# A change to a kernel

A Trainium2 kernel in Tile. Each change is traced through the code before it is run; then its result is given, and at the end why.

## The inputs

From the reference program:

~~~python
D_MODEL = 2048
BATCH = 1
SEQ = 256
DEPTH = 1
MEM_LEN = 256
D_MIX = 2 * D_MODEL
GM_WIDTH = D_MODEL // 2 * 2 // 2 * 2 // 2
GM_WIDTH = D_MIX // 2
GM_GROUPS = 4
GM_CHUNK = 128
SSM_WIDTH = D_MIX - GM_WIDTH
SSM_HEADDIM = 64
SSM_HEADS = SSM_WIDTH // SSM_HEADDIM
SSM_GROUPS = 8
SSM_STATE = 128
SSM_CONV = 4
SSM_CHUNK = 128
SSM_CONV_CH = SSM_WIDTH + 2 * SSM_GROUPS * SSM_STATE
IN_COLS = 2 * GM_WIDTH + SSM_WIDTH + SSM_CONV_CH + SSM_HEADS
XA_HEADS = 4
XA_HEADDIM = D_MODEL // XA_HEADS
D_FF = 5632
EPS = 1e-6
kernel_name = "hybrid_gmlp_ssd_macaron_memxattn"
_drawn_inputs = setup_inputs
def setup_inputs(seed: int = 0) -> dict:
    key = jax.random.key(seed)
    ks = jax.random.split(key, 32)
    f32 = jnp.float32
    def nrm(k, shape, scale):
        return jax.random.normal(k, shape, f32) * scale
    def gain(k, shape):
        return 1.0 + 0.1 * jax.random.normal(k, shape, f32)
    L = DEPTH
    dt0 = jnp.exp(jax.random.uniform(ks[12], (L, SSM_HEADS), f32) * (np.log(0.1) - np.log(0.001)) + np.log(0.001))
    dt_bias = dt0 + jnp.log(-jnp.expm1(-dt0))
    return {
        "x": nrm(ks[0], (BATCH, SEQ, D_MODEL), 1.0),
        "mem": nrm(ks[1], (BATCH, MEM_LEN, D_MODEL), 1.0),
        "ffn1_norm": gain(ks[2], (L, D_MODEL)),
        "ffn1_w_gu": nrm(ks[3], (L, D_MODEL, 2 * D_FF), D_MODEL ** -0.5),
        "ffn1_w_down": nrm(ks[4], (L, D_FF, D_MODEL), D_FF ** -0.5),
        "mix_norm": gain(ks[5], (L, D_MODEL)),
        "w_in": nrm(ks[6], (L, D_MODEL, IN_COLS), D_MODEL ** -0.5),
        "gm_v_norm": gain(ks[7], (L, GM_WIDTH)),
        "gm_w_s": nrm(ks[8], (L, GM_GROUPS, GM_CHUNK, GM_CHUNK), GM_CHUNK ** -0.5),
        "gm_b_s": gain(ks[9], (L, GM_GROUPS, GM_CHUNK)),
        "ssm_conv_w": nrm(ks[10], (L, SSM_CONV, SSM_CONV_CH), SSM_CONV ** -0.5),
        "ssm_conv_b": nrm(ks[11], (L, SSM_CONV_CH), 0.02),
        "ssm_dt_bias": dt_bias,
        "ssm_a_log": jnp.log(jax.random.uniform(ks[13], (L, SSM_HEADS), f32, 1.0, 16.0)),
        "ssm_d": gain(ks[14], (L, SSM_HEADS)),
        "ssm_norm": gain(ks[15], (L, SSM_WIDTH)),
        "w_out": nrm(ks[16], (L, D_MIX, D_MODEL), D_MIX ** -0.5),
        "xa_norm": gain(ks[17], (L, D_MODEL)),
        "mem_norm": gain(ks[18], (L, D_MODEL)),
        "xa_w_q": nrm(ks[19], (L, D_MODEL, D_MODEL), D_MODEL ** -0.5),
        "xa_w_kv": nrm(ks[20], (L, D_MODEL, 2 * D_MODEL), D_MODEL ** -0.5),
        "xa_w_o": nrm(ks[21], (L, D_MODEL, D_MODEL), D_MODEL ** -0.5),
        "ffn2_norm": gain(ks[22], (L, D_MODEL)),
        "ffn2_w_gu": nrm(ks[23], (L, D_MODEL, 2 * D_FF), D_MODEL ** -0.5),
        "ffn2_w_down": nrm(ks[24], (L, D_FF, D_MODEL), D_FF ** -0.5),
        "final_norm": gain(ks[25], (D_MODEL,)),
    }
def setup_inputs(seed=0):
    import zlib
    import numpy as np
    out = dict(_drawn_inputs(seed))
    spreads = {}
    factors = {'ssm_conv_b': 3.972, 'xa_norm': 7.312, 'mem_norm': 5.096, 'ffn2_norm': 6.719}
    for name, (base, spread) in spreads.items():
        noise = np.random.default_rng([zlib.crc32(name.encode()), seed]).standard_normal(out[name].shape)
        drawn = base * np.exp(spread * noise) if base else spread * noise
        out[name] = __import__('jax').numpy.asarray(drawn.astype(out[name].dtype))
    for name, factor in factors.items():
        out[name] = (out[name] * factor).astype(out[name].dtype)
    return out
~~~

## The kernel

This version passes the check below. Parts that the changes do not touch are left out, as marked.

~~~python
from contextlib import ExitStack
import concourse.bass as bass
import concourse.tile as tile
from concourse import mybir
from concourse.masks import make_identity
from concourse._compat import with_exitstack
F32 = mybir.dt.float32
F32R = mybir.dt.float32r
U16 = mybir.dt.uint16
AF = mybir.ActivationFunctionType
ALU = mybir.AluOpType
AX = mybir.AxisListType
PSUM = bass.MemoryType.PSUM
DRAM = bass.MemoryType.DRAM
P = 128
D = 2048
S = 256
NT = S // P
DFF = 5632
GM = 2048
SSM = 2048
HEADS = 32
HD = 64
GROUPS = 8
REP = HEADS // GROUPS
CONV = 4
XH = 4
XD = D // XH
EPS = 1e-6
BIG = 3.0e38
NC = 512
KG = 4
KP = 2
LOG1P_TERMS = 9
C_FFN1, C_MIX, C_SSM, C_XA, C_MEM, C_FFN2 = (16 * i for i in range(6))
C_CW = 96
C_CB = C_CW + 128
C_GB = C_CB + 32
N_COLS = C_GB + 4
@with_exitstack
def hybrid_layer(ctx: ExitStack, tc: tile.TileContext, x, xt, mem, memt, w_gu1, w_dn1, w_in, w_s, w_out,
                 w_q, w_kv, w_o, w_gu2, w_dn2, cols, rows, gm_vn, fin, out):
    nc = tc.nc
    const = ctx.enter_context(tc.tile_pool(name="const", bufs=1))
    wraw = ctx.enter_context(tc.tile_pool(name="wraw", bufs=3))
    whigh = ctx.enter_context(tc.tile_pool(name="whigh", bufs=3))
    wlow = ctx.enter_context(tc.tile_pool(name="wlow", bufs=2))
    wsum = ctx.enter_context(tc.tile_pool(name="wsum", bufs=1))
    wshigh = ctx.enter_context(tc.tile_pool(name="wshigh", bufs=1))
    wslow = ctx.enter_context(tc.tile_pool(name="wslow", bufs=1))
    big = ctx.enter_context(tc.tile_pool(name="big", bufs=12))
    tmp = ctx.enter_context(tc.tile_pool(name="tmp", bufs=7))
    small = ctx.enter_context(tc.tile_pool(name="small", bufs=2))
    mm = ctx.enter_context(tc.tile_pool(name="mm", bufs=8, space=PSUM))
    dram = ctx.enter_context(tc.tile_pool(name="dram", bufs=1, space=DRAM))
    steps, put_off = [0], []
    def pe(ins):
        return tc.keep_in_program_order(ins)
    def matmul(out, lhsT, rhs, start=False, stop=False):
        return pe(nc.tensor.matmul(out, lhsT=lhsT, rhs=rhs, start=start, stop=stop))
    def transpose(out, in_, identity):
        return pe(nc.tensor.transpose(out=out, in_=in_, identity=identity))
    def later(fn, by=1, bankless=False):
        put_off.append((steps[0] + by, len(put_off), fn, bankless))
    def step(shut=False, of=1):
        steps[0] += of
        for job in sorted(put_off, key=lambda j: j[:2]):
            if job[0] <= steps[0] and (job[3] or not shut):
                put_off.remove(job)
                job[2]()
    def slot(shape, dtype, name):
        return big.tile(shape, dtype, name=name, tag="slot")
    def half_k(dtype, name):
        return tmp.tile([P, NC], dtype, name=name, tag="t2k")
    def side(name):
        return mm.tile([P, NC], F32, name=name, tag="bank")
    h = [const.tile([P, NT, NC], F32, name=f"h{n}") for n in range(4)]
    x_v = x.rearrange("(t p) d -> p t d", p=P)
    def x_load(i, queue=nc.sync):
        c = i * KP * P
        queue.dma_start(out=h[c // NC][:, :, c % NC:c % NC + KP * P], in_=x_v[:, :, c:c + KP * P])
    def turned_load(w, i, queue, to=None):
        to = half_k(F32, "turned").rearrange("p (k s) -> p k s", k=KP) if to is None else to
        queue.dma_start(out=to, in_=w[i * KP * P:(i + 1) * KP * P, :].rearrange("(k p) s -> p k s", p=P))
        return to
    x_turned = {0: turned_load(xt, 0, nc.scalar)}
    col = const.tile([P, N_COLS], F32, name="col")
    nc.sync.dma_start(out=col[:, :C_MIX], in_=cols[:, :C_MIX])
    x_turned[2] = turned_load(xt, 2, nc.scalar)
    warm = const.tile([P, 1], F32, name="warm")
    nc.vector.memset(warm, 0.0)
    nc.scalar.activation(warm, warm, AF.Silu)
    rowb = const.tile([P, 3, HEADS], F32, name="rowb")
    ident = const.tile([P, P], F32, name="ident")
    make_identity(nc, ident)
    ones = const.tile([P, P], F32, name="ones")
    nc.gpsimd.memset(ones, 1.0)
    neghalf = const.tile([P, NT], F32, name="neghalf")
    nc.gpsimd.memset(neghalf, -0.5)
    pair = const.tile([2 * HEADS, HEADS], F32, name="pair")
    nc.gpsimd.tensor_tensor(out=pair, in0=ident[:2 * HEADS, :HEADS], in1=ident[:2 * HEADS, HEADS:2 * HEADS], op=ALU.add)
    PLAIN = {(0, 0): 0, (0, 1): 1, (1, 0): 2, (1, 1): 3}
    FOR_SUMS = {(0, 0): 0, (1, 0): 1, (1, 1): 2, (0, 1): 3}
    def behind(instructions):
        order = ExitStack()
        for ins in instructions:
            order.enter_context(tc.issue_after(ins))
        return order
    last_load = []
    def from_dram(lined=True, **kw):
        with behind(last_load if lined and planned else ()):
            ins = nc.sync.dma_start(**kw).ins
        if lined:
            last_load[:] = [ins]
    def load(w, r0, cs, at, fine=False):
        raw = wraw.tile([P, 2 * KP, NC], F32, name="raw")
# ... lines 117 to 134 left out
    ready, planned = {}, []
    def plan(w, r0, cs, kinds, order=None):
        for i in order or range(len(kinds)):
            planned.append((w, r0 + i * KP * P, cs, FOR_SUMS if kinds[i] == "S" else PLAIN))
    def weights(w, r0, cs, at):
        key = id(w), r0, cs
        raw = ready.pop(key) if key in ready else load(w, r0, cs, at)
        if planned and planned[0][0] is w and planned[0][1:3] == (r0, cs):
            planned.pop(0)
            for item in planned[:2]:
                if (id(item[0]), *item[1:3]) not in ready:
                    ready[id(item[0]), item[1], item[2]] = load(*item)
        return raw
    last_cast = []
    def high(pool, x, n):
        t = pool.tile([P, 2 * KP, NC], F32R, name="hi")
        with behind(last_cast):
            last_cast[:] = [nc.scalar.copy(out=t[:, :n], in_=x[:, :n]).ins]
        return t
    last_split = []
    def split_op(**kw):
        with behind(last_split):
            last_split[:] = [nc.vector.tensor_tensor(**kw).ins]
    def low(pool, x, hi, n):
        t = pool.tile([P, 2 * KP, NC], F32R, name="lo")
        split_op(out=t[:, :n], in0=x[:, :n], in1=hi[:, :n].bitcast(F32), op=ALU.subtract)
        return t
    def split(raw, fine=False):
        if not fine:
            hi = high(whigh, raw, 2 * KP)
            return hi, low(wlow, raw, hi, 2 * KP)
        hi = whigh.tile([P, 2 * KP, NC], F32R, name="hi")
        lo = wlow.tile([P, 2 * KP, NC], F32R, name="lo")
        for b in range(2 * KP):
            nc.scalar.copy(out=hi[:, b], in_=raw[:, b])
            split_op(out=lo[:, b], in0=raw[:, b], in1=hi[:, b].bitcast(F32), op=ALU.subtract)
        return hi, lo
    def split_sums(raw):
        t = wsum.tile([P, 4, NC], F32, name="sum")
        split_op(out=t[:, 0:2], in0=raw[:, 0:3:2], in1=raw[:, 3:4].broadcast_to([P, 2, NC]), op=ALU.add)
        split_op(out=t[:, 2], in0=t[:, 0], in1=raw[:, 2], op=ALU.add)
        split_op(out=t[:, 3], in0=t[:, 2], in1=raw[:, 1], op=ALU.add)
        hi = high(whigh, raw, 3)
        lo = low(wlow, raw, hi, 3)
        thi = high(wshigh, t, 4)
        tlo = low(wslow, t, thi, 4)
        return [(hi[:, i], lo[:, i]) for i in range(3)] + [(thi[:, i], tlo[:, i]) for i in range(4)]
    def proj_tok(w, r0, xts, cs, evac, kts=D // P):
        n = kts // KP
        ps = {}
        for i in range(n):
            hi, lo = split(weights(w, r0 + i * KP * P, cs, PLAIN))
            order = [(t, k) for k in range(KP) for t in range(NT)]
            if i in (0, n - 1):
                order.sort()
            for t, k in order:
                if t not in ps:
                    ps[t] = [side("acc") for _ in range(2)]
                kt = i * KP + k
                xt = xts[kt // KG][:, kt % KG, :]
                xh, xl = xt[:, t * P:(t + 1) * P], xt[:, S + t * P:S + (t + 1) * P]
                first, last = kt == 0, kt == n * KP - 1
                for j in range(2):
                    matmul(ps[t][j], xh, hi[:, 2 * k + j], start=first)
                    matmul(ps[t][j], xh, lo[:, 2 * k + j])
                for j in range(2):
                    matmul(ps[t][j], xl, hi[:, 2 * k + j], stop=last)
                if last:
                    evac(t, ps[t])
            step()
    SOWN = {"m2": (2, 1), "m3": (7, 2), "m4": (3, 6)}
    SHARED = {"m1": (0, 0), "m6": (6, 5), "m5": (5, 3), "m7": (4, 4)}
    HOME = {(0, 0): "m2", (0, 1): "m3", (1, 0): "m4", (1, 1): "c11"}
    def tokens(x, k, t=None):
        f, n = (0, NT) if t is None else (t, 1)
        if len(x.shape) == 4:
            return tuple(x[:, i, 2 * k + f:2 * k + f + n].rearrange("p f s -> p (f s)") for i in range(2))
        return tuple(x[:, k, i * S + f * P:i * S + (f + n) * P] for i in range(2))
    def proj_sum(w, r0, xps, kinds, cs, mid, evac, order=None, fine=0, by_token=False):
        n = len(kinds)
        order = list(range(n)) if order is None else order
        s_at = [m for m, i in enumerate(order) if kinds[i] == "S"]
        c_at = [m for m, i in enumerate(order) if kinds[i] == "C"]
        banks = {}
        def product(name, pairs, stop):
            start = name not in banks
            if start:
                banks[name] = side("acc")
            seq = [x for ah, al, bh, bl in pairs for x in ((ah, bh), (ah, bl), (al, bh))]
            for m, (a, b) in enumerate(seq):
                matmul(banks[name], a, b, start=start and m == 0, stop=stop and m == len(seq) - 1)
# ... lines 226 to 276 left out
    def proj_feat(w, xts, n0):
        ps = {}
        n = D // P // (2 * KP)
        for i in range(n):
            raw = wraw.tile([P, 2 * KP, NC], F32, name="raw")
            from_dram(out=raw, in_=w[2 * i * KP * P:2 * (i + 1) * KP * P, n0:n0 + NC].rearrange(
                "(k p) n -> p k n", p=P))
            hi, lo = split(raw)
            order = [(k, c) for k in range(2 * KP) for c in range(4)]
            if i in (0, n - 1):
                order.sort(key=lambda kc: kc[1])
            for a in range(0, len(order), 4):
                for w_part in (hi, lo):
                    for k, c in order[a:a + 4]:
                        kt = 2 * i * KP + k
                        if c not in ps:
                            ps[c] = side("acc")
                        xt = xts[kt // KG][:, kt % KG, :]
                        w_kc = w_part[:, k, c * P:(c + 1) * P]
                        if w_part is hi:
# ... lines 297 to 300 left out
        return [ps[c] for c in range(4)]
    def sum_sq(ss, src):
        junk = half_k(F32, "junk")
        return nc.scalar.activation(junk, src, AF.Square, accum_out=ss)
    def rstd_of(ss, name):
        n = ss.shape[1]
        r = small.tile([P, n], F32, name=f"rstd_{name}", bufs=1)
        ms = small.tile([P, n], F32, name="ms")
        nc.vector.tensor_reduce(out=ms, in_=ss, axis=AX.X, op=ALU.add)
        nc.vector.tensor_scalar(out=ms, in0=ms, scalar1=1.0 / D, scalar2=EPS, op0=ALU.mult, op1=ALU.add)
        nc.gpsimd.tensor_tensor(out=r, in0=ms, in1=neghalf[:, :n], op=ALU.pow)
        return r
    def write_planes(srcs, n=NC):
        planes = dram.tile([len(srcs) * P, 2, n], U16, name="planes", tag="planes", bufs=4)
        for t, src in enumerate(srcs):
            halves = tmp.tile([P, 2 * n], U16, name="halves", tag="t2k")
            nc.scalar.copy(out=halves.rearrange("p (b n) -> p b n", b=2),
                           in_=src.bitcast(U16).rearrange("p (n b) -> p b n", b=2))
            nc.gpsimd.dma_start(out=planes[t * P:(t + 1) * P].rearrange("p b n -> p (b n)"), in_=halves)
        return planes
    def read_turned(to, planes, c0, n, lined=False):
        from_dram(lined, out=to, in_=planes[:, :, c0:c0 + n].rearrange("s b n -> (s b) n"), transpose=True)
    def turn_over(srcs, by, put, lined=False):
        planes = write_planes(srcs)
        def fetch(q, by):
            to = half_k(F32, "turned")
            read_turned(to.bitcast(U16).rearrange("p (k s) -> p k s", k=KP), planes, q * P, KP * P, lined)
            later(lambda: put(to.rearrange("p (k s) -> p k s", k=KP), q), by=by[1], bankless=True)
        for q in (0, 2):
            at = by[q] if isinstance(by, dict) else by
            later(lambda q=q, at=at: fetch(q, at), by=at[0] + (0 if lined else q / 4), bankless=True)
    def in_turn(src, last, op, c0=None):
        if not src.tensor.name.startswith("turned") or c0 is not None and c0 < C_MIX:
            return op()
        with behind(last):
            ins = op()
        last[:] = [ins.ins]
        return ins
    def to_operand(srcs, dst, q, c0=None, of=None):
        of = q if of is None else of
        if isinstance(srcs, list):
            ps = side("tpose").rearrange("p (k s) -> p k s", k=2)
            for k in range(2):
                for t in range(NT):
                    transpose(out=ps[:, k, t * P:(t + 1) * P],
                              in_=srcs[t][:, (of + k) * P:(of + k + 1) * P], identity=ident)
        else:
            ps = srcs
        if c0 is None:
            hi = in_turn(ps, last_cast, lambda: nc.scalar.copy(out=dst[:, q:q + 2, :S], in_=ps))
            lo = in_turn(ps, last_split, lambda: nc.vector.tensor_tensor(
                out=dst[:, q:q + 2, S:], in0=ps, in1=dst[:, q:q + 2, :S].bitcast(F32), op=ALU.subtract))
        else:
            scs = [col[:, c0 + of + k:c0 + of + k + 1] for k in range(2)]
            for k in range(2):
                hi = in_turn(ps, last_cast, lambda k=k: nc.scalar.activation(
# ... lines 357 to 361 left out
        return hi.ins, lo.ins
    def operand_later(srcs, to, name, c0=None, by=1):
        def half(q):
            if q == 0:
                to.append(slot([P, KG, 2 * S], F32R, name))
            return to_operand(srcs, to[at], q, c0)
        at = len(to) + sum(1 for o in owed if o is to)
        owed.append(to)
        def first():
            owed.remove(to)
            assert len(to) == at
            half(0)
            later(lambda: half(2), by=0)
        later(first, by)
    def operand_turned(srcs, to, name, c0=None, by=(1, 4), lined=False):
        at = len(to) + sum(1 for o in owed if o is to)
        owed.append(to)
        def put(src, q):
            if q == 0:
                owed.remove(to)
                assert len(to) == at
                to.append(slot([P, KG, 2 * S], F32R, name))
            to_operand(src, to[at], q, c0)
        turn_over(srcs, by, put, lined)
    owed = []
    class Pieces(dict):
        def __init__(self, kinds, name, donor=None):
            self.kinds, self.name, self.half, self.made, self.donor = kinds, name, None, {}, donor
            self.due = 0
        def add(self, srcs, q, c0):
            return self.put(len(self), srcs, q, c0)
        def home(self, at):
# ... lines 394 to 404 left out
            return dst
        def put(self, at, srcs, q, c0):
            dst = self.home(at)
            if self.kinds[at] == "C":
# ... lines 409 to 417 left out
            self.made[at] = self.sums(dst, ps, None if c0 is None else c0 + q)
        def sums(self, dst, ps, c0=None):
            in_sbuf = ps.tensor.name.startswith("turned")
            if not in_sbuf or c0 is not None:
# ... lines 422 to 426 left out
            else:
                for k in range(2):
                    in_turn(ps, last_cast, lambda k=k: nc.scalar.activation(
                        a[:, 2 * k:2 * k + 2], ps[:, 2 * k:2 * k + 2], AF.Copy, scale=col[:, c0 + k:c0 + k + 1]), c0)
            b = half_k(F32, "forms").rearrange("p (f s) -> p f s", f=4)
            in_turn(ps, last_split, lambda: nc.vector.tensor_tensor(
                out=b[:, 0:2], in0=a[:, 1:2].broadcast_to([P, 2, P]), in1=a[:, 0:4:3], op=ALU.subtract), c0)
            nc.vector.tensor_tensor(out=b[:, 2], in0=a[:, 0], in1=b[:, 1], op=ALU.subtract)
            nc.vector.tensor_tensor(out=b[:, 3], in0=a[:, 2], in1=b[:, 2], op=ALU.subtract)
            for x, f0, f1 in ((a, 0, 4), (b, 4, 8)):
                hi = in_turn(x, last_cast, lambda: nc.scalar.copy(out=dst[:, 0, f0:f1], in_=x))
                lo = nc.vector.tensor_tensor(out=dst[:, 1, f0:f1], in0=x, in1=dst[:, 0, f0:f1].bitcast(F32),
                                             op=ALU.subtract)
            return hi.ins, lo.ins
        def turn_later(self, srcs, by, c0=None, at=None, lined=False):
            if at is None:
                at = self.due
                self.due += 2
            turn_over(srcs, by, lambda to, q: self.put(at + q // 2, to, q, c0), lined)
        def later(self, srcs, c0=None, by=1):
            for q in (0, 2):
                later(lambda q=q: self.add(srcs, q, c0), by)
    class Normed:
        def __init__(self, name, c0, kinds=None, bys=None, stats_by=3):
            self.bys, self.stats_by = bys, stats_by
            self.name, self.c0 = name, c0
            self.xts = [] if kinds is None else Pieces(kinds, f"xp_{name}")
            self.ss = small.tile([P, NT, 4], F32, name=f"ss_{name}", bufs=1)
        def chunk(self, n, by=1):
            srcs = [h[n][:, t, :] for t in range(NT)]
            if n < 2 and not isinstance(self.xts, Pieces):
                operand_turned(srcs, self.xts, f"xt_{self.name}{n}", self.c0 + n * KG, (2.5 + 1.5 * n, 2.5))
                self.stats(n)
            elif n < 2 and self.name == "ffn2":
                self.xts.turn_later(srcs, {0: (5 + n, 0.9), 2: (7 + n / 2, 2.5)}, self.c0 + n * KG, 2 * n, lined=True)
                later(lambda: self.stats(n), self.stats_by)
            elif n < 2 and self.name == "xa":
                self.xts.turn_later(srcs, (5 + 1.5 * n, 1.5), self.c0 + n * KG, 2 * n, lined=True)
                later(lambda: self.stats(n), self.stats_by)
            elif isinstance(self.xts, Pieces):
                for i in (2 * n, 2 * n + 1):
                    later(lambda i=i: self.xts.put(i, srcs, i % 2 * KP, self.c0 + n * KG),
                          self.bys.get(i, by))
                later(lambda: self.stats(n), self.stats_by)
            else:
                operand_later(srcs, self.xts, f"xt_{self.name}{n}", self.c0 + n * KG, by)
                self.stats(n)
        def stats(self, n):
            for t in range(NT):
                sum_sq(self.ss[:, t, n:n + 1], h[n][:, t, :])
            if n == 3:
                self.rstd = rstd_of(self.ss, self.name)
    def axpy(y, a, x):
        return nc.vector.scalar_tensor_tensor(out=y, in0=x, scalar=a, in1=y, op0=ALU.mult, op1=ALU.add)
    def parts_of(banks):
        m1, m6, m5, m7 = banks
        a, z, y, y2 = (half_k(F32, "part") for _ in range(4))
        nc.scalar.copy(out=a, in_=m1)
        total(z, m6, a, ALU.subtract)
        total(y, m5, z)
        total(z, m7, z)
        total(y2, m7, y)
        return a, y, z, y2
    def add_sum(w, r0, xps, kinds, order, scale, done=None, each=None, by_token=False):
        for n in (0, 2):
            def mid(banks):
                m1, m6, m5, m7 = banks
                a, v, y = (half_k(F32, "part") for _ in range(3))
                nc.scalar.copy(out=a, in_=m1)
                total(v, m6, a, ALU.subtract)
                axpy(h[n][:, 0, :], scale, a)
                total(y, m5, v)
                total(v, m7, v)
                axpy(h[n + 1][:, 0, :], scale, y)
                total(y, m7, y)
                axpy(h[n][:, 1, :], -scale, v)
                axpy(h[n + 1][:, 1, :], scale, y)
            def evac(t, j, ps):
                ins = axpy(h[n + j][:, t, :], scale, ps)
                if each is not None:
                    each(n + j, t, ins)
            proj_sum(w, r0, xps, kinds[n // 2], (n * NC, (n + 1) * NC), mid, evac, order,
                     by_token=by_token and n == 2)
            if done is not None:
                done(n)
                done(n + 1)
    def total(out, a, b, op=ALU.add):
        nc.vector.tensor_tensor(out=out, in0=a, in1=b, op=op)
    GU_KINDS, GU_ORDER = "CSCSCSCC", [0, 2, 1, 4, 3, 6, 5, 7]
    FIRST_KINDS, FIRST = "CCCCCSCC", [0, 2, 4, 6, 1, 3, 5, 7]
    DN_KINDS = {5: ("CCSCSCSCCC", None), 6: ("CCCCSCCSCCSS", [0, 1, 4, 2, 7, 3, 5, 10, 6, 11, 8, 9])}
    def ffn(nrm, w_gu, w_dn, done=None, each=None, fine=0, by_token=False):
        for c_from, c_to in ((0, 5), (5, 11)):
            kinds, turn = DN_KINDS[c_to - c_from]
            hts = Pieces(kinds, "hid", nrm.xts)
            for c in range(c_from, c_to):
                m = {}
                gs = []
                def mid(banks):
                    m["m1"], m["y"], m["z"], m["y2"] = parts_of(banks)
                def evac(t, j, ps):
                    g, u = (m["z"], m["y2"]) if t else (m["m1"], m["y"])
                    if j == 0:
                        total(g, ps, g, ALU.subtract if t else ALU.add)
                        nc.scalar.activation(g, g, AF.Silu, scale=nrm.rstd[:, t:t + 1])
                        return
                    total(u, ps, u)
                    nc.vector.scalar_tensor_tensor(out=g, in0=u, scalar=nrm.rstd[:, t:t + 1], in1=g,
                                                   op0=ALU.mult, op1=ALU.mult)
                    gs.append(g)
# ... lines 537 to 544 left out
    BYS = {4: 1, 6: 1.5, 5: 2.5, 7: 3}
    n1 = Normed("ffn1", C_FFN1, GU_KINDS)
    def first_load(i, fine=False):
        ready[id(w_gu1), i * KP * P, (0, DFF)] = load(w_gu1, i * KP * P, (0, DFF), PLAIN, fine)
# ... lines 549 to 552 left out
    def x_operand(i, then=None):
        n1.xts.put(i, x_turned.pop(i), i % 2 * KP, n1.c0 + i // 2 * KG)
        if then is not None:
            x_turned[then] = turned_load(xt, then, nc.sync)
    def h_fetch(n):
        with behind(last_split):
            nc.vector.memset(h[n][:, :, 0:NC:KP * P], 0.0)
        for i in (2 * n, 2 * n + 1):
            x_load(i, nc.gpsimd)
    idle = h[3][:, 0, :S]
    nc.vector.memset(idle, 0.0)
    def keep_busy(n):
        ps = side("idle")
        for i in range(n):
            matmul(ps[:, :S], idle[:, :P], idle, start=True, stop=True)
    keep_busy(5)
    x_operand(0)
    for i, then, by in ((2, 6, 0.5), (4, 1, 1), (6, 3, 2), (1, 5, 3), (3, 7, 4), (5, None, 5), (7, None, 6)):
# ... lines 571 to 575 left out
    def late_loads():
        with behind(n1.xts.made[7]):
            nc.vector.memset(col[:, C_MIX:], 0.0)
            nc.vector.memset(rowb, 0.0)
        nc.gpsimd.dma_start(out=col[:, C_MIX:], in_=cols[:, C_MIX:])
        nc.gpsimd.dma_start(out=rowb, in_=rows.rearrange("(o r) h -> o r h", o=1).broadcast_to([P, 3, HEADS]))
    later(late_loads, by=12)
    nx = Normed("mix", C_MIX)
    ffn(n1, w_gu1, w_dn1, nx.chunk, fine=3)
    misc = wsum.tile([P, 4, NC], F32, name="sum").rearrange("p a n -> p (a n)")
# ... lines 586 to 588 left out
    misc2 = wshigh.tile([P, 4, NC], F32, name="hi").rearrange("p a n -> p (a n)")
# ... lines 590 to 595 left out
    U0, V0, Z0, X0, B0, DT0 = 0, GM, 2 * GM, 2 * GM + SSM, 2 * GM + 2 * SSM, 2 * GM + 2 * SSM + 2048
    rstd = nx.rstd
    def spread_rstd():
        rb_ps = side("rb")
        for t in range(NT):
            diag = half_k(F32, "diag")
            nc.vector.tensor_scalar(out=diag[:, :P], in0=ident, scalar1=rstd[:, t:t + 1], scalar2=None, op0=ALU.mult)
            matmul(rb_ps[:, t * P:(t + 1) * P], ones, diag[:, :P], start=True, stop=True)
        nc.scalar.copy(out=rstd_b, in_=rb_ps[:, :S])
    later(spread_rstd, by=3)
    PAD = CONV - 1
# ... lines 607 to 610 left out
    def gather(ps):
        xis = []
        for q in range(2):
            low_terms = half_k(F32, "lows").rearrange("p (c s) -> p c s", c=2)
            for i in range(2):
                xi = xin[turn[0] % len(xin)]
                turn[0] += 1
                nc.scalar.copy(out=low_terms[:, i], in_=ps[2 * q + i][:, S:])
                nc.vector.tensor_tensor(out=xi[:, PAD:], in0=ps[2 * q + i][:, :S], in1=low_terms[:, i], op=ALU.add)
                xis.append(xi)
        return xis
    def conv_silu(xi, ct, out_):
        nc.vector.tensor_tensor(out=xi[:, PAD:], in0=xi[:, PAD:], in1=rstd_b, op=ALU.mult)
        acc = half_k(F32, "cacc")[:, :S]
        for k in range(CONV):
            wk = col[:, C_CW + k * 32 + ct:C_CW + k * 32 + ct + 1]
            if k == 0:
                nc.scalar.activation(acc, xi[:, :S], AF.Copy, scale=wk)
            else:
                nc.vector.scalar_tensor_tensor(out=acc, in0=xi[:, k:k + S], scalar=wk, in1=acc,
                                               op0=ALU.mult, op1=ALU.add)
        nc.scalar.activation(out_, acc, AF.Silu, bias=col[:, C_CB + ct:C_CB + ct + 1])
    raw_dt = wraw.tile([P, KG, NC], F32, name="raw")
    raw_dt = raw_dt[:, 0, :].rearrange("p (k h) -> p k h", h=HEADS)
    nc.sync.dma_start(out=raw_dt, in_=w_in[:, DT0:DT0 + HEADS].rearrange("(k p) h -> p k h", p=P))
    def raw_dts():
        wd = whigh.tile([P, 2 * KP, NC], F32R, name="hi").rearrange("p a n -> p (a n)")[:, :2 * NC]
        wd = wd.rearrange("p (k h) -> p k h", h=2 * HEADS)
        nc.scalar.copy(out=wd[:, :, :HEADS], in_=raw_dt)
        nc.vector.tensor_tensor(out=wd[:, :, HEADS:], in0=raw_dt, in1=wd[:, :, :HEADS].bitcast(F32), op=ALU.subtract)
        pdt = side("dt")
        for k in range(D // P):
            matmul(pdt[:2 * HEADS, :], wd[:, k, :], nx.xts[k // KG][:, k % KG, :],
                   start=(k == 0), stop=(k == D // P - 1))
        dtf = half_k(F32, "dtf")
        nc.scalar.copy(out=dtf[:2 * HEADS, :], in_=pdt[:2 * HEADS, :])
        later(lambda: make_dt(dtf))
    def make_dt(dtf):
# ... lines 649 to 656 left out
        sp = [small.tile([P, NT, HEADS], F32, name=f"sp{i}", bufs=1) for i in range(3)]
        ex = small.tile([P, NT + 1, HEADS], F32, name="ex", bufs=1)
# ... lines 659 to 661 left out
        nc.scalar.activation(ex, ex, AF.Exp, scale=-1.0)
# ... lines 663 to 679 left out
    dt = small.tile([P, NT, HEADS], F32, name="dt", bufs=1)
    cum = small.tile([P, NT, HEADS], F32, name="cum", bufs=1)
    ecum = small.tile([P, HEADS], F32, name="ecum", bufs=1)
    cum_rows = dram.tile([NT, HEADS * P], F32, name="cum_rows")
    def make_cum(dta):
        cts = []
        for t in range(NT):
            cps = side("cps")
            matmul(cps[:HEADS, :P], dta[:, t, :], upper, start=True, stop=True)
            ct = half_k(F32, "cumt")
            nc.scalar.copy(out=ct[:HEADS, :P], in_=cps[:HEADS, :P])
            nc.gpsimd.dma_start(out=cum_rows[t].rearrange("(h l) -> h l", h=HEADS), in_=ct[:HEADS, :P])
            cts.append(ct)
        later(lambda: cum_tokens(cts))
    def cum_tokens(cts):
        for t in range(NT):
            cps = side("cps")
            transpose(out=cps[:, :HEADS], in_=cts[t][:HEADS, :P], identity=ident[:HEADS, :HEADS])
            nc.vector.tensor_copy(out=cum[:, t, :], in_=cps[:, :HEADS])
        nc.scalar.activation(ecum, cum[:, 1, :], AF.Exp)
    y = [slot([P, HEADS, HD], F32, f"y{t}") for t in range(NT)]
    def x_tokens(c, i0, xf):
        planes = write_planes([xf[:, i, :] for i in range(2)], S)
        def fetch(t):
            h0 = (c * 4 + i0) * 2
            read_turned(y[t][:, h0:h0 + 4, :].bitcast(U16).rearrange("p h d -> p (h d)"), planes, t * P, P)
        for t in range(NT):
            later(lambda t=t: fetch(t), by=1, bankless=True)
# ... lines 708 to 718 left out
    def b_tokens(q):
        planes = dram.tile([P, 2, NC], U16, name="planes", tag="planes", bufs=4)
        halves = tmp.tile([P, 2 * NC], U16, name="halves", tag="t2k")
        halves_v = halves.rearrange("p (b g n) -> p b g n", b=2, g=4)
        for g in range(4):
            nc.scalar.copy(out=halves_v[:, :, g, :],
                           in_=bt[:, q * 4 + g, :P].bitcast(U16).rearrange("p (n b) -> p b n", b=2))
        nc.gpsimd.dma_start(out=planes.rearrange("p b n -> p (b n)"), in_=halves)
        later(lambda: read_turned(btok[:, q * 4:q * 4 + 4, :].bitcast(U16), planes, 0, NC), by=1, bankless=True)
# ... lines 728 to 734 left out
    def per_head(ap, n):
        return ap.unsqueeze(2).broadcast_to([P, ap.shape[1], n])
    dend = small.tile([P, HEADS], F32, name="dend", bufs=1)
    scan = {}
    def scan_start(t, j):
        if j == 0:
            scan["xdt"] = scan[f"xdt{t}"] = xdt = slot([P, HEADS, HD], F32, "xdt")
            nc.vector.tensor_tensor(out=xdt, in0=y[t], in1=per_head(dt[:, t, :], HD), op=ALU.mult)
            nc.vector.tensor_tensor(out=y[t], in0=y[t], in1=per_head(rowb[:, 2, :], HD), op=ALU.mult)
        dec = slot([P, 16, P], F32, "dec")
        nc.gpsimd.dma_start(
            out=dec.rearrange("p h l -> p (h l)"),
            in_=cum_rows[t:t + 1, j * 16 * P:(j + 1) * 16 * P].broadcast_to([P, 16 * P]))
        later(lambda: scan_decay(t, j, dec), by=1.5)
# ... lines 749 to 763 left out
    def scan_apply(t, j):
# ... lines 765 to 778 left out
        else:
            for q in range(4):
                yo = side("yo")
                for i in range(2):
                    g = q * 2 + i
                    matmul(yo[:, i * S:(i + 1) * S], ctr[:, g, P:], scan["states"][:, g, :], start=True, stop=True)
                tq = half_k(F32, "yoff").rearrange("p (h d) -> p h d", d=HD)
                nc.vector.tensor_tensor(out=tq, in0=yo.rearrange("p (h d) -> p h d", d=HD),
                                        in1=per_head(ecum[:, q * 8:q * 8 + 8], HD), op=ALU.mult)
                ys = y[t][:, q * 8:q * 8 + 8, :]
                nc.vector.tensor_tensor(out=ys, in0=ys, in1=tq, op=ALU.add)
    def scan_states():
        scan["states"] = states = wslow.tile([P, GROUPS, REP * HD], F32, name="lo")
        xdt = scan["xdt0"]
        for q in range(4):
            st = side("st").rearrange("p (g d) -> p g d", g=2)
            for i in range(2):
                g = q * 2 + i
                matmul(st[:, i, :], btok[:, g, :], xdt[:, g * REP:(g + 1) * REP, :], start=True, stop=True)
            nc.any.tensor_copy(out=states[:, q * 2:q * 2 + 2, :], in_=st)
    nc.gpsimd.dma_start(out=wst, in_=w_s.rearrange("g s t -> s g t"))
    nc.gpsimd.affine_select(out=wst, in_=wst, pattern=[[0, 4], [1, P]], compare_op=ALU.is_ge, fill=0.0,
                            base=0, channel_multiplier=-1)
    v = [slot([P, 4, NC], F32, f"v{t}") for t in range(NT)]
    ss_v = small.tile([P, NT, 4], F32, name="ss_v", bufs=1)
    for i, (by, to) in enumerate(((3, 8), (8, 12), (14, 18.5), (18.5, 23))):
        later(lambda i=i: scan_start(i // 2, i % 2), by=by)
        later(lambda i=i: scan_apply(i // 2, i % 2), by=to)
    OUT_KINDS = "CCCCSCSC", "SCSCSCSC"
    OUT_TURNS = "CCCCCCSC" + OUT_KINDS[1], OUT_KINDS[0] + OUT_KINDS[1]
    XA_KINDS, MEM_KINDS, O_KINDS = "CCCCCSCS", "CCCCCCSS", "CCCSCSCC"
    XA_ORDER, MEM_ORDER = [0, 1, 2, 5, 3, 7, 4, 6], [0, 1, 2, 6, 3, 7, 4, 5]
    for c0 in (V0, U0, Z0):
        for c in (c0, c0 + 2 * NC):
            plan(w_in, 0, (c, c + NC), "C" * 8)
    for n in (0, 2):
        plan(w_out, 0, (n * NC, (n + 1) * NC), OUT_TURNS[n // 2])
    for w, c0, kinds, order in ((w_q, 0, XA_KINDS, XA_ORDER), (w_kv, 0, MEM_KINDS, MEM_ORDER), (w_kv, D, MEM_KINDS, MEM_ORDER)):
        for hd in (0, 2):
            plan(w, 0, (c0 + hd * XD, c0 + (hd + 1) * XD), kinds, order)
    for n in (0, 2):
        plan(w_o, 0, (n * NC, (n + 1) * NC), O_KINDS)
    plan(w_gu2, 0, (0, DFF), FIRST_KINDS, FIRST)
    for c in (0, 2):
        def evac(t, ps):
            for j in range(2):
                nc.scalar.activation(v[t][:, c + j, :], ps[j], AF.Gelu_apprx_tanh, scale=rstd[:, t:t + 1])
                sum_sq(ss_v[:, t, c + j:c + j + 1], v[t][:, c + j, :])
        proj_tok(w_in, 0, nx.xts, (V0 + c * NC, V0 + (c + 1) * NC), evac)
    wss = []
    def mixed_weights():
        rstd_v = rstd_of(ss_v, "v")
        for t in range(NT):
            w1 = half_k(F32, "wss").rearrange("p (g t) -> p g t", g=4)
            nc.vector.tensor_scalar(out=w1, in0=wst, scalar1=rstd_v[:, t:t + 1], scalar2=None, op0=ALU.mult)
            wss.append(w1)
    def make_mixed(g):
        wn = half_k(F32, "wn")
        nc.gpsimd.dma_start(out=wn, in_=gm_vn[:, g * NC:(g + 1) * NC].broadcast_to([P, NC]))
        for t in range(NT):
            mx = side("mixed")
            matmul(mx, wss[t][:, g, :], v[t][:, g, :], start=True, stop=True)
            nc.vector.tensor_tensor(out=v[t][:, g, :], in0=mx, in1=wn, op=ALU.mult)
    mixed_weights()
    for g in range(4):
        later(lambda g=g: make_mixed(g), by=2 + g)
    ats = Pieces(OUT_KINDS[0], "at")
    for c in (0, 2):
        gss = [[], []]
        def evac(t, ps):
            for j in range(2):
                g = half_k(F32, "gate")
                nc.scalar.activation(g, ps[j], AF.Gelu_apprx_tanh, scale=rstd[:, t:t + 1])
                nc.vector.scalar_tensor_tensor(out=g, in0=v[t][:, c + j, :],
                                               scalar=col[:, C_GB + c + j:C_GB + c + j + 1],
                                               in1=g, op0=ALU.add, op1=ALU.mult)
                gss[j].append(g)
        proj_tok(w_in, 0, nx.xts, (U0 + c * NC, U0 + (c + 1) * NC), evac)
        for j in range(2):
            ats.turn_later(gss[j], (5 + j, 1 + (j == 0)), lined=True)
    ss_m = small.tile([P, NT, 4], F32, name="ss_m", bufs=1)
    for c in (0, 2):
        def evac(t, ps):
            for j in range(2):
                g = half_k(F32, "gate")
                nc.scalar.activation(g, ps[j], AF.Silu, scale=rstd[:, t:t + 1])
                ys = y[t][:, (c + j) * 8:(c + j + 1) * 8, :].rearrange("p h d -> p (h d)")
                nc.vector.tensor_tensor(out=ys, in0=ys, in1=g, op=ALU.mult)
                sum_sq(ss_m[:, t, c + j:c + j + 1], ys)
        proj_tok(w_in, 0, nx.xts, (Z0 + c * NC, Z0 + (c + 1) * NC), evac)
    rstd_m = rstd_of(ss_m, "m")
    mts = Pieces(OUT_KINDS[1], "mt")
    def m_operand(c):
        gs = []
        for t in range(NT):
            ys = y[t][:, c * 8:c * 8 + 8, :].rearrange("p h d -> p (h d)")
            nc.vector.tensor_scalar(out=ys, in0=ys, scalar1=rstd_m[:, t:t + 1], scalar2=None, op0=ALU.mult)
            gs.append(ys)
        if c < 2:
            mts.later(gs, C_SSM + c * KG)
        else:
            mts.turn_later(gs, (4.5, 2.9), C_SSM + c * KG, 2 * c, lined=True)
    for c in range(4):
        later(lambda c=c: m_operand(c), by=(1, 2, 1.5, 2.5)[c], bankless=c > 1)
    na = Normed("xa", C_XA, XA_KINDS, {4: 1, 6: 1, 5: 1.5, 7: 2}, 8)
    class Both:
        made = {}
        def __getitem__(self, i):
            return ats[i] if i < 8 else mts[i - 8]
    add_sum(w_out, 0, Both(), OUT_TURNS, None, 1.0, na.chunk)
    def split_to(dst, src):
        nc.scalar.copy(out=dst[:, :, :S], in_=src)
        nc.vector.tensor_tensor(out=dst[:, :, S:], in0=src, in1=dst[:, :, :S].bitcast(F32), op=ALU.subtract)
    def prep_mem():
        ss_mem = small.tile([P, NT, 4], F32, name="ss_mem", bufs=1)
# ... lines 894 to 897 left out
                nc.scalar.activation(m_t[:, c, :], m_t[:, c, :], AF.Square, accum_out=ss_mem[:, t, c:c + 1])
        turned = []
        for half in range(2):
            two = slot([P, 4, KP, S], F32, "memturned")
            for i in range(4):
                turned_load(memt, half * 4 + i, nc.gpsimd, two[:, i])
                turned.append(two[:, i])
        return turned, rstd_of(ss_mem, "mem")
    def heads(w, xps, kinds, order, c, take):
        parts = {}
        def mid(banks):
            parts.update(enumerate(parts_of(banks)))
        def evac(t, j, ps):
            x = parts[2 * t + j]
            total(x, ps, x, ALU.subtract if (t, j) == (1, 0) else ALU.add)
            take(j, t, x)
        proj_sum(w, 0, xps, kinds, (c, c + XD), mid, evac, order)
    qts, kts, mem_ts = [], [], Pieces(MEM_KINDS, "memt")
    def by_head(to, name, scale=None):
        got = {}
        def take(j, t, x):
            got[j, t] = x
            if scale is not None:
                nc.scalar.mul(x, x, scale[:, t:t + 1])
            if t == 1:
                operand_turned([got[j, 0], got[j, 1]], to, name, by=(5 + j, 0.9), lined=True)
        return take
    for hd in (0, 2):
        heads(w_q, na.xts, XA_KINDS, XA_ORDER, hd * XD, by_head(qts, "qt"))
        if hd == 0:
            mem_turned, rstd_mem = prep_mem()
        for at, by in (((0, 2), (1, 2), (2, 6), (3, 6.5), (4, 7), (5, 7.5)), ((6, 1), (7, 2)))[hd // 2]:
            later(lambda at=at: mem_ts.put(at, mem_turned[at], at % 2 * KP, C_MEM + at // 2 * KG), by=by)
    lscale = small.tile([P, NT], F32, name="lscale", bufs=1)
    nc.gpsimd.tensor_scalar(out=lscale, in0=na.rstd, scalar1=float(XD) ** -0.5, scalar2=None, op0=ALU.mult)
    pts = []
    def attend(hd, kt):
# ... lines 935 to 941 left out
        mx = small.tile([P, NT], F32, name="mx")
        nc.vector.tensor_reduce(out=mx, in_=lg, axis=AX.X, op=ALU.max)
        nc.vector.scalar_tensor_tensor(out=mx, in0=mx, scalar=-1.0, in1=lscale, op0=ALU.mult, op1=ALU.mult)
        pr = half_k(F32, "probs").rearrange("p (t m) -> p t m", t=NT)
        sm = small.tile([P, NT], F32, name="sm")
        for t in range(NT):
# ... lines 948 to 952 left out
        planes = write_planes([pr[:, t, :] for t in range(NT)], S)
        later(lambda: turn_probs(hd, planes), by=7.5 if hd < 2 else 5.5, bankless=True)
    def turn_probs(hd, planes):
        to = half_k(F32, "turned")
        read_turned(to.bitcast(U16).rearrange("p (k s) -> p k s", k=KP), planes, 0, S, lined=True)
        later(lambda: split_probs(hd, to.rearrange("p (m s) -> p m s", m=2)), by=0.9, bankless=True)
    def split_probs(hd, tps):
        if hd % 2 == 0:
            pts.append(slot([P, 2, 2, 2 * S], F32R, "pts"))
        to_operand(tps, pts[hd // 2][:, hd % 2], 0)
# ... lines 963 to 976 left out
        at = len(ots)
# ... lines 978 to 982 left out
    for hd in (0, 2):
        vvs = [slot([P, 2, 2, XD], F32R, "vv") for _ in range(2)]
        def take(j, m, x):
            nc.scalar.mul(vvs[j][:, m, 0, :], x, rstd_mem[:, m:m + 1])
            nc.vector.scalar_tensor_tensor(out=vvs[j][:, m, 1, :], in0=x, scalar=rstd_mem[:, m:m + 1],
                                           in1=vvs[j][:, m, 0, :].bitcast(F32), op0=ALU.mult, op1=ALU.subtract)
# ... lines 989 to 994 left out
    ss_f = small.tile([P, NT, 4], F32, name="ss_f", bufs=1)
    o_v = out.rearrange("(t p) d -> p t d", p=P)
    fws, pre = {}, {}
    def finish(n, t, added):
# ... lines 999 to 1004 left out
        if n == 2:
            pre[t] = small.tile([P, 1], F32, name=f"pre{t}", bufs=1)
# ... lines 1007 to 1010 left out
        r = small.tile([P, 1], F32, name=f"rstd_f{t}", bufs=1)
        ms = small.tile([P, 1], F32, name="ms")
# ... lines 1013 to 1026 left out
def kernel(**inputs):
# ... lines 1028 to 1031 left out
    def per_partition(v):
        return np.ascontiguousarray(v.reshape(-1, P).T)
# ... lines 1034 to 1045 left out
    args = {k: nc.dram_tensor(f"in_{k}", v.shape, mybir.dt.from_np(v.dtype), kind="ExternalInput").ap()
            for k, v in arrays.items()}
    out = nc.dram_tensor("out_0", (S, D), F32, kind="ExternalOutput").ap()
# ... lines 1049 to 1053 left out
~~~

## The check

Each version is built for the chip and then run in the instruction-level simulator with its race detector on. The run must end, and the outputs must be finite and agree with the reference within bounds. A version can fail by a data race, a semaphore race, a deadlock, NaN or inf, wrong values, a read of memory that it has not written, or a refusal by the build. The simulator fills memory that was never written with NaN and refuses most reads of bytes that still belong to an earlier tile. Tile gives a tile its slot at its first write; tiles of one tag take their slots in the order in which the code first writes them, while other ready work may be reordered; a deadlock over slots is found when the kernel is built.

## Change 1, to the kernel above

~~~diff
--- before.py
+++ after.py
@@ -310,8 +310,8 @@
         nc.vector.tensor_scalar(out=ms, in0=ms, scalar1=1.0 / D, scalar2=EPS, op0=ALU.mult, op1=ALU.add)
         nc.gpsimd.tensor_tensor(out=r, in0=ms, in1=neghalf[:, :n], op=ALU.pow)
         return r
-    def write_planes(srcs, n=NC):
-        planes = dram.tile([len(srcs) * P, 2, n], U16, name="planes", tag="planes", bufs=4)
+    def write_planes(srcs, n=NC, name="planes", bufs=4):
+        planes = dram.tile([len(srcs) * P, 2, n], U16, name=name, tag=name, bufs=bufs)
         for t, src in enumerate(srcs):
             halves = tmp.tile([P, 2 * n], U16, name="halves", tag="t2k")
             nc.scalar.copy(out=halves.rearrange("p (b n) -> p b n", b=2),
@@ -321,7 +321,7 @@
     def read_turned(to, planes, c0, n, lined=False):
         from_dram(lined, out=to, in_=planes[:, :, c0:c0 + n].rearrange("s b n -> (s b) n"), transpose=True)
     def turn_over(srcs, by, put, lined=False):
-        planes = write_planes(srcs)
+        planes = write_planes(srcs) if isinstance(srcs, list) else srcs
         def fetch(q, by):
             to = half_k(F32, "turned")
             read_turned(to.bitcast(U16).rearrange("p (k s) -> p k s", k=KP), planes, q * P, KP * P, lined)
@@ -455,6 +455,8 @@
         def chunk(self, n, by=1):
             srcs = [h[n][:, t, :] for t in range(NT)]
             if n < 2 and not isinstance(self.xts, Pieces):
+                if n == 0:
+                    self.planes = srcs = write_planes(srcs, NC, "kept", 1)
                 operand_turned(srcs, self.xts, f"xt_{self.name}{n}", self.c0 + n * KG, (2.5 + 1.5 * n, 2.5))
                 self.stats(n)
             elif n < 2 and self.name == "ffn2":
@@ -808,9 +810,10 @@
     OUT_TURNS = "CCCCCCSC" + OUT_KINDS[1], OUT_KINDS[0] + OUT_KINDS[1]
     XA_KINDS, MEM_KINDS, O_KINDS = "CCCCCSCS", "CCCCCCSS", "CCCSCSCC"
     XA_ORDER, MEM_ORDER = [0, 1, 2, 5, 3, 7, 4, 6], [0, 1, 2, 6, 3, 7, 4, 5]
+    IN_KINDS, IN_ORDER = "SSCCCCCC", [2, 3, 4, 5, 0, 6, 1, 7]
     for c0 in (V0, U0, Z0):
         for c in (c0, c0 + 2 * NC):
-            plan(w_in, 0, (c, c + NC), "C" * 8)
+            plan(w_in, 0, (c, c + NC), *((IN_KINDS, IN_ORDER) if c >= U0 + 2 * NC and c0 != V0 else ("C" * 8,)))
     for n in (0, 2):
         plan(w_out, 0, (n * NC, (n + 1) * NC), OUT_TURNS[n // 2])
     for w, c0, kinds, order in ((w_q, 0, XA_KINDS, XA_ORDER), (w_kv, 0, MEM_KINDS, MEM_ORDER), (w_kv, D, MEM_KINDS, MEM_ORDER)):
@@ -842,30 +845,48 @@
     mixed_weights()
     for g in range(4):
         later(lambda g=g: make_mixed(g), by=2 + g)
+    def summed(w, xps, kinds, order, cs, take):
+        parts = {}
+        def mid(banks):
+            parts.update(enumerate(parts_of(banks)))
+        def evac(t, j, ps):
+            x = parts[2 * t + j]
+            total(x, ps, x, ALU.subtract if (t, j) == (1, 0) else ALU.add)
+            take(j, t, x, x)
+        proj_sum(w, 0, xps, kinds, cs, mid, evac, order)
+    class Mixed:
+        made, sums = {}, Pieces("SS", "xs")
+        def __getitem__(self, i):
+            return self.sums[i] if IN_KINDS[i] == "S" else nx.xts[i // 2][:, i % 2 * KP:(i % 2 + 1) * KP]
+    def in_proj(c0, c, take):
+        cs = (c0 + c * NC, c0 + (c + 1) * NC)
+        if c0 == Z0 or c:
+            return summed(w_in, Mixed(), IN_KINDS, IN_ORDER, cs, take)
+        def evac(t, ps):
+            for j in range(2):
+                take(j, t, half_k(F32, "gate"), ps[j])
+        proj_tok(w_in, 0, nx.xts, cs, evac)
     ats = Pieces(OUT_KINDS[0], "at")
+    Mixed.sums.turn_later(nx.planes, (9, 1.9), C_MIX, lined=True)
     for c in (0, 2):
         gss = [[], []]
-        def evac(t, ps):
-            for j in range(2):
-                g = half_k(F32, "gate")
-                nc.scalar.activation(g, ps[j], AF.Gelu_apprx_tanh, scale=rstd[:, t:t + 1])
-                nc.vector.scalar_tensor_tensor(out=g, in0=v[t][:, c + j, :],
-                                               scalar=col[:, C_GB + c + j:C_GB + c + j + 1],
-                                               in1=g, op0=ALU.add, op1=ALU.mult)
-                gss[j].append(g)
-        proj_tok(w_in, 0, nx.xts, (U0 + c * NC, U0 + (c + 1) * NC), evac)
+        def take(j, t, g, x):
+            nc.scalar.activation(g, x, AF.Gelu_apprx_tanh, scale=rstd[:, t:t + 1])
+            nc.vector.scalar_tensor_tensor(out=g, in0=v[t][:, c + j, :],
+                                           scalar=col[:, C_GB + c + j:C_GB + c + j + 1],
+                                           in1=g, op0=ALU.add, op1=ALU.mult)
+            gss[j].append(g)
+        in_proj(U0, c, take)
         for j in range(2):
-            ats.turn_later(gss[j], (5 + j, 1 + (j == 0)), lined=True)
+            ats.turn_later(gss[j], (5 + j, 0.9 + (j > 0) * 0.1), lined=True)
     ss_m = small.tile([P, NT, 4], F32, name="ss_m", bufs=1)
     for c in (0, 2):
-        def evac(t, ps):
-            for j in range(2):
-                g = half_k(F32, "gate")
-                nc.scalar.activation(g, ps[j], AF.Silu, scale=rstd[:, t:t + 1])
-                ys = y[t][:, (c + j) * 8:(c + j + 1) * 8, :].rearrange("p h d -> p (h d)")
-                nc.vector.tensor_tensor(out=ys, in0=ys, in1=g, op=ALU.mult)
-                sum_sq(ss_m[:, t, c + j:c + j + 1], ys)
-        proj_tok(w_in, 0, nx.xts, (Z0 + c * NC, Z0 + (c + 1) * NC), evac)
+        def take(j, t, g, x):
+            nc.scalar.activation(g, x, AF.Silu, scale=rstd[:, t:t + 1])
+            ys = y[t][:, (c + j) * 8:(c + j + 1) * 8, :].rearrange("p h d -> p (h d)")
+            nc.vector.tensor_tensor(out=ys, in0=ys, in1=g, op=ALU.mult)
+            sum_sq(ss_m[:, t, c + j:c + j + 1], ys)
+        in_proj(Z0, c, take)
     rstd_m = rstd_of(ss_m, "m")
     mts = Pieces(OUT_KINDS[1], "mt")
     def m_operand(c):
@@ -904,14 +925,7 @@
                 turned.append(two[:, i])
         return turned, rstd_of(ss_mem, "mem")
     def heads(w, xps, kinds, order, c, take):
-        parts = {}
-        def mid(banks):
-            parts.update(enumerate(parts_of(banks)))
-        def evac(t, j, ps):
-            x = parts[2 * t + j]
-            total(x, ps, x, ALU.subtract if (t, j) == (1, 0) else ALU.add)
-            take(j, t, x)
-        proj_sum(w, 0, xps, kinds, (c, c + XD), mid, evac, order)
+        summed(w, xps, kinds, order, (c, c + XD), lambda j, t, x, _: take(j, t, x))
     qts, kts, mem_ts = [], [], Pieces(MEM_KINDS, "memt")
     def by_head(to, name, scale=None):
         got = {}
~~~

### Trace

1. The hunks, in order.
   - `write_planes` gains `name` and `bufs`. They go to a DRAM tile's name, tag and count.
   - `turn_over` accepts planes that are already written.
   - `Normed.chunk(0)` of the non-Pieces norm keeps its planes under tag "kept", one buffer.
   - `IN_KINDS`, `IN_ORDER` and a conditional `plan` for `w_in`.
   - `summed`, `Mixed` and `in_proj` are new. `Mixed.sums` takes two pieces "xs" from tag "slot". The projections take PSUM tag "bank", tag "t2k", and the one-buffer pools wsum, wshigh and wslow.
   - The U and Z evacuations become `take`. The `ats` delays change from 2 and 1 to 0.9 and 1.0.
   - `heads` becomes a wrapper over `summed`.

2. Who writes "kept" before it is read? `self.planes = srcs = write_planes(srcs, NC, "kept", 1)` runs at `nx.chunk(0)`. It copies `h[0]` for both tokens into [256, 2, 512] U16. `operand_turned(srcs, ...)` then reaches `turn_over`, where `isinstance(srcs, list)` is false, so `planes = srcs`. Only `nx` has a plain list for `xts`: n1, na and ffn2 carry Pieces. One tile is made for one buffer, so nothing recycles it, and `Mixed.sums.turn_later(nx.planes, ...)` reads finished planes. The tile framework orders the GpSimd write before the transposing read. The Trainium skill forbids two transposing streams in flight together; this read uses the same `nc.sync` transpose as the others. Closed.

3. Do the second planes readings give the right numbers? q=0 reads columns 0..255 and goes to piece 0; q=2 reads columns 256..511 and goes to piece 1. `put` passes `c0 + q`, so the gains are `col` 16,17 and then 18,19. Those are k-tiles 0..3, the rows of `xts[0]`. `h[0]` is not changed between chunk 0 and the output projection, and the planes are a snapshot in any case. The values match.

4. Do indices and plan agree? `Mixed()[i]` for i=2 gives `nx.xts[1][:, 0:2]`, and i=7 gives `nx.xts[3][:, 2:4]`. These are 3-D, and `tokens` slices `x[:, k, i * S + ...]` within 512 columns. Pieces 0 and 1 are the S forms, indexed as 4-D. The plan condition is c >= 1024 with c0 != V0. For U, c=0 is plain and c=1024 is mixed; for Z, 4096 and 5120 are both mixed. For V, 2048 and 3072 are plain. `in_proj` uses `c0 == Z0 or c`, the same set. The cs tuples are (1024,1536), (4096,4608) and (5120,5632) on both sides, so the prefetched S weights carry FOR_SUMS. Parts of `proj_sum` and `load` are left out.

5. Is each S piece made before its use? Count steps from V's start as 0: V ends at 16 and the first U projection at 24. `turn_later` is called at 16 with (9, 1.9), so both fetches fall at 25 and the puts at 26.9, run at step 27. The second U projection covers 24..32 with order 2,3,4,5,0,... Piece 0 is at position 4, about step 28, and piece 1 at position 6. The puts come first, assuming one step per position in the unseen body. Closed.

6. Do the big slots overflow twelve? The last `scan_apply` falls at 23, so xdt, dec and the scan operands are finished before 27. At 27 the live ones are `xts[1..3]` (3), y (2), v (2) and xs (2), which is 9. `xts[0]` had its last reader in the plain U projection ending at 24. The first four `ats` pieces, all C, add 2 slots by 31: 11. v ends at 32, giving 9. Pieces 4..7, S C S C, add 3 by step 39: 12. This counts two C pieces per slot, as `half` suggests; `home` is partly left out. It is exactly full. The `mts` pieces start only after Z ends at 48, when `xts` and xs have had their last readers. No tile waits on a later one.

7. Do the single-buffer sum pools clash with `misc`, `misc2` and `states`? The first new `split_sums` is at about 28. `states` is read last by `scan_apply` at 23. wst, if it lies in `misc`, is read by `mixed_weights` at 16. rstd_b and the conv buffers are read before V. Z's `take` reads only rstd, y, its part and the scratch. The later owners then wait only for earlier instructions. The contents of both misc tiles are partly unseen, but no printed reader lies after 23.

8. PSUM: `SOWN`, `SHARED` and `HOME` name m1..m7 and c11, which is 8 banks against `bufs=8`. Could a postponed job want a bank while they are all held? `make_mixed` runs at 18..21, inside the plain projection. The scan ends by 23. The turned puts are marked `bankless=True` and read SBUF. Inside 24..48 no printed non-bankless job remains. As far as PSUM goes, each projection's first products wait for the previous evacuations, which depend only on earlier products. Closed.

9. Could tag "t2k", seven buffers, be overrun while the four parts live? `parts_of` takes four at `mid`, in position 6. In U's second projection the `ats` fetches at 29 and 30 have puts at 30 and 31, all C, with two "turned" tiles at a time: 4+2=6. In Z's first, the fetches are at 37 and 38. The first pair is put at 37.9, run at step 38 ahead of the second fetch at 38. The second pair is put at step 39: four parts, two turned and one "forms" make 7. Does an S put need a second scratch tile? With no c0 and a turned source, the printed test `not in_sbuf or c0 is not None` is false, so the source itself seems to serve as `a`; those lines are partly left out. For xs a second one is taken at step 27, before any part exists. At evacuation in Z, `junk` makes 5. The count stays at 7.

10. Is the arithmetic of `take` right? In `summed` the index 2t+j maps (0,0) to a, (0,1) to y, (1,0) to z and (1,1) to y2, with subtraction only for (1,0). That is what `heads` did. `take(j, t, x, x)` activates in place on one SBUF tile, with scale `rstd[:, t:t + 1]`, legal for ScalarE. In the plain case g is SBUF and x is PSUM, as before. `gss[j]` gets t=0 then t=1 if `proj_sum` evacuates tokens in order. The y slice indices are unchanged. `heads` drops only the duplicate argument.

11. Weighing. Names, plan keys, gains and readiness all agree. The riskiest new demand is space in turn: 12 of 12 slots and 7 of 7 scratch tiles at step 39. The first closes because `xts[0]` has no reader after the plain U projection, since `IN_KINDS[i] == "S"` sends pieces 0 and 1 to `sums`. The second closes because the 0.9 delay puts the first pair before the second fetch. What is left is a slot deadlock hidden in the unseen lines. The forecast is a pass.

Verdict before the run: it passes the check (chance of passing: 77 in 100).

### Result

The version passed the check.

## Why change 1 passed

A near version deadlocked:

~~~text
DeadlockException: Deadlock detected!
Tile raw_8705 (needed by I-8706, InstDMACopy from kernel.py::112) is waiting for a slot of tag 'raw' (without tag= or offset=, a tile's tag is its name) of pool 'wraw' (bufs=3); all of that tag's slots are held by raw_8554, raw_8588, raw_8655.
Tile part_8617 (needed by I-8622, InstTensorTensor from kernel.py::516) is waiting for a slot of tag 't2k' of pool 'tmp' (bufs=7); all of that tag's slots are held by part_8614, part_8615, part_8616, turned_8550, turned_8552, turned_8584, turned_8586.
If the tiles on a line above must be live at the same time, raise bufs= for their tag or give some of them another tag.
[cut]
~~~

From that version to this one:

~~~diff
--- before.py
+++ after.py
@@ -879,5 +879,5 @@
         in_proj(U0, c, take)
         for j in range(2):
-            ats.turn_later(gss[j], (5 + j, 1 + (j == 0)), lined=True)
+            ats.turn_later(gss[j], (5 + j, 0.9 + (j > 0) * 0.1), lined=True)
     ss_m = small.tile([P, NT, 4], F32, name="ss_m", bufs=1)
     for c in (0, 2):
~~~

The easiest place to break is tag `t2k` of pool `tmp` (7 buffers). `summed` brings `parts_of` into the U and Z projections, with four "part" tiles. `turn_later` may hold "turned" tiles at the same time.

In the near version, delays `1 + (j == 0)` give fetches at T+5 and T+6 and all puts at T+7. Four turned tiles therefore overlap. The message lists turned_8550, 8552, 8584, 8586 and part_8614 to 8616, which is 7 of 7. part_8617 waits, likely `y2`, first written by `total(y2, m7, y)`. Likely the puts that free the turned tiles sit behind the first write of an S put's "forms" tile (`in_turn`, `behind(last_split)`), and that tile takes its `t2k` slot only after `y2`. raw_8705 would wait behind the same puts; the message names only the two waiting tiles and the holders of their slots.

Here `0.9 + (j > 0) * 0.1` makes the first puts due at T+5.9. `step` sorts by due time, so at T+6 they run before the second fetch. Only one pair is carried past a step: 4 + 2 = 6, or 7 with "forms".

The rule comes from the code's slot counts and the message. The old delays were safe in the starting kernel because `proj_tok` takes no part tiles. The near version gives no program.

On a chip. No chip run of this version is shown, and a pass in the simulator leaves that open.

The trace in hindsight. The forecast was right. Step 9 decided it: puts at 37.9 run at step 38 "ahead of the second fetch at 38", which leaves two turned tiles beside four parts. With the near delays the same count would be 4 + 4 = 8 against 7, as the message shows. 

Steps 5 and 9 rested on left-out `proj_sum` lines for when pieces are read and when `mid` runs. Step 6 rested on `home`, and step 7 on the unseen misc tiles. Step 9's second scratch tile rested on the left-out part of `sums`. The pass settles that no slot deadlock hides in those lines; the exact counts of 12 slots and 7 scratch tiles stay unconfirmed.

To carry over. When a projection gains scratch tiles from a tag that postponed loads also use, add the new tiles to the loads in flight at each step. Take the order of jobs within a step from their fractional due times.
